# A change to a kernel

A Trainium2 kernel in raw Bass. Each change is traced through the code before it is run; then its result is given, and at the end why.

## The inputs

From the reference program:

~~~python
D_MODEL = 1024
BATCH = 1
SEQ = 256
DEPTH = 2
EXPAND = 2
D_INNER = EXPAND * D_MODEL
N_MEM = 256
EPS = 1e-6
NEG = -1e30
BIG = 1e30
POOL_WINDOWS = (2, 4, 8, 16)
POOL_WIDTH = 3 * D_INNER // 8
POOL_GROUP = POOL_WIDTH // len(POOL_WINDOWS)
RET_HEADS = 4
RET_DK = 128
RET_DV = 192
RET_CHUNK = 128
ROPE_BASE = 10000.0
MEM_HEADS = 4
MEM_DH = 128
MEM_WIDTH = MEM_HEADS * MEM_DH
NSA_HEADS = 12
NSA_KV = 2
NSA_HPG = NSA_HEADS // NSA_KV
NSA_DH = 128
CMP_BLOCK = 32
CMP_STRIDE = 16
CMP_HIDDEN = 256
SLC_BLOCK = 64
SLC_TOPK = 8
WINDOW = 512
NSA_QBLOCK = 32
REL_BUCKETS = 32
REL_MAX_DIST = 128
EVEN_SPLITS = (POOL_WIDTH, RET_HEADS * RET_DK, RET_HEADS * RET_DK, RET_HEADS * RET_DV, MEM_WIDTH, D_INNER)
ODD_SPLITS = (NSA_HEADS * NSA_DH,) + (NSA_KV * NSA_DH,) * 6 + (3 * NSA_HEADS, MEM_WIDTH, D_INNER)
EVEN_COLS = sum(EVEN_SPLITS)
ODD_COLS = sum(ODD_SPLITS)
GRID_W = 64
NA_HEADS = 8
NA_HEAD_DIM = 64
NA_WIN_ROWS = 8
NA_WIN_COLS = 16
MLA_HEADS = 8
MLA_Q_RANK = 384
def setup_inputs(seed=0):
    out = dict(first_inputs(seed))
    for name, value in second_inputs(seed + 1).items():
        if name != "x":
            out[name + "_2"] = value
    return out
def setup_inputs(seed=0):
    import zlib
    import numpy as np
    out = dict(_drawn_inputs(seed))
    spreads = {}
    factors = {'mem_norm_g': 8.0,
     'od_cmp_pe': 3.039,
     'od_cmp_b1': 8.0,
     'norm_mix_2': 7.392,
     'na_rpb_2': 6.171,
     'mla_q_norm_2': 8.0,
     'mla_kv_norm_2': 8.0,
     'norm_moe_2': 3.784,
     'norm_ple_2': 178.154,
     'norm_final_2': 181.211}
    for name, (base, spread) in spreads.items():
        noise = np.random.default_rng([zlib.crc32(name.encode()), seed]).standard_normal(out[name].shape)
        drawn = base * np.exp(spread * noise) if base else spread * noise
        out[name] = __import__('jax').numpy.asarray(drawn.astype(out[name].dtype))
    for name, factor in factors.items():
        out[name] = (out[name] * factor).astype(out[name].dtype)
    return out
~~~

## The kernel

This version passes the check below. Parts that the changes do not touch are left out, as marked.

~~~python
from contextlib import ExitStack
import numpy as np
import concourse.bass as bass
from concourse import mybir
ALU = mybir.AluOpType
ACT = mybir.ActivationFunctionType
F32 = mybir.dt.float32
AX = mybir.AxisListType.X
P = 128
T = 256
TT = T // P
D = 1024
KC = D // P
# ... lines 14 to 17 left out
RH, RDK, RDV = 4, 128, 192
HALFV = RDV // 2
MH = 4
NH, NKV, HPG = 12, 2, 6
CB, CS, NCMP = 32, 16, 15
# ... lines 23 to 28 stand in the diff
NADR, NADC = 15, 31
GRIDW = 64
MLH, MLN, MLR, MLV = 8, 64, 32, 64
QR, KVR = 384, 256
NE, CAP = 16, 32
NBIAS = 5 * NADC + GRIDW
GC_MEM, GC_EVEN, GC_ODD, GC_POOL, GC_B1, GC_L = 0, 8, 16, 24, 32, 36
GL = 29
GROWS = GC_L + LAYERS * GL
def const_arrays():
# ... lines 39 to 41 left out
    def put(name, a):
        a = np.asarray(a, np.float32).reshape(P, -1)
        at[name] = (sum(c.shape[1] for c in cols), a.shape[1])
        cols.append(a)
# ... lines 46 to 61 left out
    put("namask", np.where((kc >= start[:, None]) & (kc < start[:, None] + 16), 0.0, NEG))
# ... lines 63 to 68 stand in the diff
    dec = np.where(diff >= 0, np.exp(lg[:, None, None] * np.maximum(diff, 0)), 0.0) * RDK ** -0.5
    decay = dec.transpose(1, 0, 2).reshape(P, RH * T).astype(np.float32)
# ... lines 71 to 74 left out
    hot = np.zeros((BUCKETS + 1, 512), np.float32)
    hot[bucket, np.arange(512)] = 1.0
# ... lines 77 to 81 left out
        self.eng, self.sem, self.base, self.n, self.saved = eng, sem, 0, 0, []
    def link(self, ins):
        self.n += 1
        ins.then_inc(self.sem, 1)
        self.eng.wait_ge(self.sem, self.base + self.n)
# ... lines 87 to 108 left out
def attention(heads, fill, s="S", t="T", v="V"):
    fill = list(fill)
    take = lambda: [fill.pop(0)] if fill else []
# ... lines 112 to 115 left out
        out += [(t, h)] + take() + [(v, h)]
# ... lines 117 to 123 stand in the diff
        + [("RS", 0)] + proj("e_gate", 4) + [("RS", 1), ("RO", 0)] + proj("e_gate", 5)
        + [("RS", 2), ("RT", 0), ("RO", 1)] + proj("e_gate", 6) + proj("e_za", 1)
# ... lines 126 to 134 stand in the diff
          for e in [("NT", h)] + ([("NS", h + 1)] if h + 1 < NH else [])
# ... lines 136 to 140 left out
LAYER = (proj("naq", 0, 1) + proj("nak", 0, 1) + proj("nav", 0, 1)
# ... lines 142 to 152 stand in the diff
        k = FIRST_TASKS.index((name, i))
# ... lines 154 to 156 left out
    before = len(range(b, len(FIRST_TASKS), PBANKS))
# ... lines 158 to 165 left out
def units_of(entry):
    if entry[0] == "proj":
        name, i = entry[1:]
        n = SHARE.get(name, 1)
        return [(name, i // n)] if i % n == 0 else []
# ... lines 171 to 182 stand in the diff
    with ctx:
        def sem(name):
            return ctx.enter_context(nc.semaphore(name))
# ... lines 186 to 188 left out
        banks = [ctx.enter_context(nc.psum_tensor(f"bank{i}", [P, 512], F32)) for i in range(8)]
        scratch = nc.dram_tensor("bias_rows", [NH, 512], F32, kind="Internal").ap()
        bias_tiles = nc.dram_tensor("bias_tiles", [P, NH, BIASW], F32, kind="Internal").ap()
        rpb_rows = nc.dram_tensor("rpb_rows", [LAYERS, P, NAH, NBIAS], F32, kind="Internal").ap()
        top = [0]
        def take(words):
            top[0] += words
            assert top[0] <= WORDS, top[0]
            return top[0] - words
        def view(off, rows, *dims, start=0):
            n = int(np.prod(dims))
            v = big[start:start + rows, off:off + n]
            if len(dims) == 1:
                return v
            names = "abcd"[:len(dims)]
            return v.rearrange(f"p ({' '.join(names)}) -> p {' '.join(names)}",
                               **{c: d for c, d in zip(names, dims)})
# ... lines 206 to 210 left out
        uT = view(take(KC * T), P, KC, T)
        ncon = sum(n for _, n in at.values())
        con_at = take(ncon)
        def con(name):
            o, n = at[name]
            return big[:, con_at + o:con_at + o + n]
        ident = con("ident")
        gT_at = take(GROWS)
        gT = view(gT_at, P, GROWS)
        gl = view(take(GL), P, GL)
        peT_at = take(64)
# ... lines 222 to 228 left out
        G_at = take(20 * T)
        G = view(G_at, P, 20, T)
        memx = view(G_at, P, TT, D)
        memT_at = take(KC * T)
        memT = view(memT_at, P, KC, T)
        finalg = view(memT_at, P, D)
        lastg = view(G_at, P, D)
        arena = top[0]
# ... lines 237 to 240 left out
        e_xq, e_mk, e_mv = (view(xq_at + 1024 * i, P, *d) for i, d in enumerate([(4, T), (4, T), (TT, 512)]))
# ... lines 242 to 249 left out
        decay = view(take(RH * T), P, RH, T)
# ... lines 251 to 255 left out
        qT_at = take(NH * T)
        qT = view(qT_at, P, NH, T)
        o_xq, o_mk, o_mv = (view(qT_at + 1024 * i, P, *d) for i, d in enumerate([(4, T), (4, T), (TT, 512)]))
        ksw = view(take(2 * NKV * T), P, 2, NKV, T)
# ... lines 260 to 270 stand in the diff
        cz, ct = view(cz_at, P, 4, 32), view(cz_at + 128, P, 4, 32)
# ... lines 272 to 285 left out
        Q = view(F_at, P, TT, MLH, MLN + MLR)
# ... lines 287 to 293 left out
        ptile = view(take(512), P, TT, T)
# ... lines 295 to 305 left out
        pwb = view(B_at + 2048, P, TT, D)
# ... lines 307 to 315 stand in the diff
        rpb_out, biastile_out = sem("rpb_out"), sem("biastile_out")
        side_in = sem("side_in")
        units_in = [sem(f"unit_in{s}") for s in range(RING)]
        begun = sem("weights_begun")
        rows_clear, setup_psum, setup_sb = sem("rows_clear"), sem("setup_psum"), sem("setup_sb")
# ... lines 321 to 326 left out
        probs_ready, pT_psum, pT_ready, pv_done, pv_read = (
            sem(n) for n in ("probs_ready", "pT_psum", "pT_ready", "pv_done", "pv_read"))
        n_sc, n_read, n_max, n_exp, n_fac, n_probs, n_tp, n_pT, n_pv, n_y = (
            sem("nsa_" + n) for n in ("scores", "scores_read", "max", "exp", "factor", "probs", "pT_psum", "pT", "pv", "y"))
        qkT_psum, qkT_ready = sem("qkT_psum"), sem("qkT_ready")
# ... lines 332 to 339 stand in the diff
            sem(n) for n in ("layer_gains", "lnT_psum", "lnT_ready", "q_rope", "QT_psum", "QT_ready", "merged"))
        wout_done, x_ready = sem("wout_done"), sem("x_ready")
        rt_psum, rt_max, rt_exp, aff_ready, rtT, rank, rankT, idx_ready = (
            sem("route_" + n) for n in ("logits", "max", "exp", "aff", "affT", "rank", "rankT", "idx"))
# ... lines 344 to 347 left out
        ple_pT, ple_pTs, ple_th = sem("ple_pT_psum"), sem("ple_pT"), sem("ple_tanh")
# ... lines 349 to 363 left out
        def wait_evicted(eng, l, name, i):
            _, b, n = task_at(l, name, i)
            eng.wait_ge(evict[b], n)
# ... lines 367 to 376 left out
        def out_at(l, j):
            return j if l is None else 2 + l
# ... lines 379 to 396 left out
# ... lines 397 to 402 stand in the diff
                         o_xq=3108, o_gate=3620)
# ... lines 404 to 450 left out
            def tall_l(m, l, n, c0, cols, r0=0, rows=None):
                rows = rows or n
                load(rows_of(m, l, n, r0, rows, c0, cols).rearrange("(k p) c -> p k c", p=P), P, rows // P, cols)
            with sp.Fori(0, LAYERS) as l:
                w.enter(l, PER_LAYER)
                for unit in LAYER_UNITS:
# ... lines 457 to 463 left out
                    elif name == "wq":
# ... lines 465 to 470 stand in the diff
                        tall_l(a["w_out_2"], l, D, 0, D, OUT_ROWS[2][unit[2]][0], 256)
                with sp.Fori(0, NE) as e:
# ... lines 473 to 477 left out
                    for half in range(2):
                        for fb in range(2):
                            src = flat(a["moe_w2_2"])[bass.ds(le * D, D), half * 512:(half + 1) * 512]
# ... lines 481 to 490 stand in the diff
            sp.dma_start(lastg, bass.AP(g.tensor, 0, [[0, P], [1, D]])).then_inc(lastg_in, 16)
            sp.wait_ge(y_out, 2)
            sp.dma_start(out[0].rearrange("(t p) d -> p t d", p=P), x).then_inc(stored, 16)
            sp.wait_ge(stored, 16)
        @block.tensor
        def _(pe):
# ... lines 497 to 506 left out
                def mark(s, ins):
                    if s.first:
                        ins.then_inc(begun, 1)
                        s.first = False
                    return ins
            unit = [None]
            def tr(dst, src):
                rows = src.shape[0]
                return nc.tensor.transpose(dst, src, ident[0:rows, 0:rows])
            def norm_T(l, j):
                pe.wait_ge(u_ready, 2 * (normT_at(l, j) + 1))
                for b in range(4):
                    for k in range(2 * b, 2 * b + 2):
                        for t in range(TT):
                            ins = tr(banks[4 + b][:, (k % 2) * T + t * P:(k % 2) * T + (t + 1) * P],
                                     u[:, t, k * P:(k + 1) * P])
                    ins.then_inc(uT_psum, 1)
            def wait_uT(l, j):
                pe.wait_ge(uT_ready, 6 * (normT_at(l, j) + 1))
# ... lines 526 to 537 left out
            def project(l, name, i):
                k, b, n = task_at(l, name, i)
                if i % SHARE.get(name, 1) == 0:
# ... lines 541 to 546 stand in the diff
                elif name in ("e_mv", "o_mv"):
# ... lines 548 to 581 left out
                elif name in ("ya", "yb"):
                    src = naT if name == "ya" else mlT
                    if name == "ya" and i == 0:
                        pe.wait_ge(pv_read, att_at(l, NAH - 1) + 1)
                    if name == "yb" and i == 0:
# ... lines 587 to 594 stand in the diff
# ... lines 595 to 597 left out
            def scores(l, h, i, kind):
                bank = banks[3 + h % 2]
# ... lines 600 to 608 stand in the diff
# ... lines 609 to 634 left out
            def values(l, h, i, kind):
# ... lines 636 to 641 stand in the diff
                        v = (e_mv if kind == "e" else o_mv)[:, kt, h * P:(h + 1) * P]
# ... lines 643 to 650 left out
            def out_proj(l, j):
# ... lines 652 to 661 left out
# ... lines 662 to 667 stand in the diff
                    U = Unit()
# ... lines 669 to 681 left out
# ... lines 682 to 702 stand in the diff
# ... lines 703 to 752 left out
                    elif what == "cmp":
# ... lines 754 to 756 left out
                        for kv in range(2):
                            pe.wait_ge(c_x, kv + 1)
# ... lines 759 to 771 stand in the diff
                        for hc in range(2):
# ... lines 773 to 829 left out
            with pe.Fori(0, LAYERS) as l:
# ... lines 831 to 833 left out
                for entry in LAYER:
# ... lines 835 to 863 left out
                    elif what == "QT":
# ... lines 865 to 869 left out
                        for hh in range(2):
                            for t in range(TT):
# ... lines 872 to 879 stand in the diff
                for t in range(TT):
                    for k in range(KC):
# ... lines 882 to 887 stand in the diff
# ... lines 888 to 890 left out
# ... lines 891 to 896 stand in the diff
# ... lines 897 to 935 left out
                    for half in range(2):
                        for t in range(TT):
# ... lines 938 to 963 stand in the diff
            rows("mem_norm_g", GC_MEM, KC, 0)
# ... lines 965 to 967 left out
            for l in range(LAYERS):
                r = GC_L + l * GL
                for c, (name, n) in zip((0, 8, 16, 24, 27), (("norm_mix_2", 8), ("norm_moe_2", 8), ("norm_ple_2", 8),
# ... lines 971 to 988 stand in the diff
                act.wait_ge(norm_rstd, norm_at(l, j) + 1)
                A(u[:, 0, :], src[:, 0, :], ACT.Copy, scale=rstd[:, 0:1]).then_inc(u_ready, 1)
            def norm_out(l, j, dst, gains):
                for b in (2, 3):
                    act.wait_ge(uT_psum, 4 * normT_at(l, j) + b + 1)
                    for k in (2 * b, 2 * b + 1):
                        A(dst[:, k, :], banks[4 + b][:, (k % 2) * T:(k % 2 + 1) * T], ACT.Copy,
                          scale=gains[:, k:k + 1]).then_inc(uT_ready, 1)
            def copy(dst, src, s):
                return A(dst, src, ACT.Copy).then_inc(s, 1)
            COPY = {
# ... lines 1000 to 1015 left out
            TANH = {"o_gl": lambda i, b: (gts, b[:, :, 0:3 * NH]),
                    "ga": lambda i, b: (G[:, 2 * i:2 * i + 2, :], b),
                    "gb": lambda i, b: (G[:, 8 + 2 * i:10 + 2 * i, :], b)}
            def evacuate(l, name, i):
                bank = bank_of(l, name, i)
                b = bank[:, :].rearrange("p (t c) -> p t c", t=2)
                if name in G_OF:
                    gi = GATES.index((name, i))
                    r = G_OF[name](i)[0]
                    wait_done(act, l, name, i)
                    if gi >= 2:
                        wait_evicted(act, l, *GATES[gi - 2])
                    A(th[0:r, gi % 2], b[0:r], ACT.Tanh, scale=0.5).then_inc(tanh_ready, 1)
                elif name in COPY:
                    wait_done(act, l, name, i)
                    if name == "e_za":
                        act.wait_ge(rows_clear, 3)
                        if i:
                            act.wait_ge(pooled_ready, i)
                    dst, src = COPY[name](i, b)
                    inc_evicted(A(dst, src, ACT.Copy), l, name, i)
                elif name in TANH:
                    wait_done(act, l, name, i)
                    dst, src = TANH[name](i, b)
                    inc_evicted(A(dst, src, ACT.Tanh, scale=0.5), l, name, i)
                elif name == "wq":
                    wait_done(act, l, name, i)
                    dst = Q[:, i % 2, 4 * (i // 2):4 * (i // 2) + 4, :]
                    inc_evicted(A(dst, bank[:, 0:384].rearrange("p (h c) -> p h c", h=4), ACT.Copy), l, name, i)
                elif name == "wkv":
                    wait_done(act, l, name, i)
                    if i % 3 < 2:
                        h0 = 4 * (i // 3) + 2 * (i % 3)
                        ins = A(KT[0:MLN, h0:h0 + 2, :], b[0:MLN], ACT.Copy)
                    else:
                        ins = A(mlv[:, :, 256 * (i // 3):256 * (i // 3) + 256], b, ACT.Copy)
                    inc_evicted(ins, l, name, i)
                elif name == "pg":
                    wait_done(act, l, name, i)
                    if i >= 2:
                        act.wait_ge(x_ple, TT + 4 * l + i - 1)
                    inc_evicted(A(th[:, i % 2], b, ACT.Tanh, scale=0.5), l, name, i)
# ... lines 1058 to 1065 left out
            def copy_pT(h, i, dst):
                act.wait_ge(pT_psum, i + 1)
# ... lines 1068 to 1103 stand in the diff
                          scale=0.5).then_inc(c_ready, 1)
# ... lines 1105 to 1124 left out
            with act.Fori(0, LAYERS) as l:
# ... lines 1126 to 1133 left out
                for entry in LAYER:
# ... lines 1135 to 1142 left out
                    elif what == "QT":
                        act.wait_ge(QT_psum, 4 * l + h + 1)
# ... lines 1145 to 1155 stand in the diff
                    copy(comb, banks[7][:, T:2 * T], comb_ready)
                    act.wait_ge(up_done, 2 * m + 1)
                    A(mth, banks[5][:, 0:256], ACT.Tanh, scale=0.5).then_inc(th_ready, 1)
                    act.wait_ge(hT_psum, m + 1)
# ... lines 1160 to 1170 stand in the diff
        @block.vector
        def _(dve):
            V = nc.vector
            steps = Steps(dve, v_step)
            def norm_stats(l, j, src):
                wait_norm_src(dve, l, j)
# ... lines 1177 to 1191 stand in the diff
                    V.scalar_tensor_tensor(out=x[:, t, :], in0=x[:, t, :], scalar=rstd[:, t:t + 1], in1=g,
# ... lines 1193 to 1202 left out
            def evacuate(l, name, i):
                evacuate_task(l, name, i)
                if name in G_OF or name in ("e_rq", "e_rk", "pool", "ya"):
                    wait_evicted(dve, l, name, i)
# ... lines 1207 to 1280 left out
            def add_out(l, j):
                for c in range(4):
                    dve.wait_ge(wout_done, 4 * out_at(l, j) + c + 1)
# ... lines 1284 to 1304 stand in the diff
                    elif what == "V":
# ... lines 1306 to 1344 left out
                    elif what == "cmp":
# ... lines 1346 to 1351 stand in the diff
                                    strided(sx_at + (kv * NKV + g) * T, P, (1, CB), (CS, NCMP)),
                                    strided(peT_at + kv * CB, P, (1, CB), (0, NCMP)), ALU.add)
# ... lines 1354 to 1359 stand in the diff
                        for n in range(4):
                            dve.wait_ge(c_z, 2 * n + 2)
# ... lines 1362 to 1401 left out
            with dve.Fori(0, LAYERS) as l:
# ... lines 1403 to 1405 left out
                for entry in LAYER:
# ... lines 1407 to 1451 left out
                    elif what == "LN":
# ... lines 1453 to 1457 left out
                        V.tensor_tensor(lnq[:, 0:2, :], half(banks[5][:, :]), gb_(24, 2), ALU.mult).then_inc(ln_ready, 1)
# ... lines 1459 to 1461 left out
# ... lines 1462 to 1467 stand in the diff
# ... lines 1468 to 1491 left out
                with dve.Fori(0, NE) as e:
# ... lines 1493 to 1508 left out
                    for half in range(2):
                        for t in range(TT):
                            dve.wait_ge(scattered, 4 * m + 2 * half + t + 1)
                            xs = x[:, t, half * 512:(half + 1) * 512]
# ... lines 1513 to 1523 stand in the diff
            norm_last(LAYERS, 0, lastg, y_out)
        @block.gpsimd
        def _(pool):
# ... lines 1527 to 1533 left out
            def norm(l, j):
                pool.wait_ge(norm_ss, 2 * (norm_at(l, j) + 1))
                if l is not None:
                    stand(pool)
                steps.link(g.tensor_scalar(ms, ss, 1.0 / D, EPS, ALU.mult, ALU.add))
                g.tensor_tensor(rstd, ms, neghalf[:, 0:2], ALU.pow).then_inc(norm_rstd, 1)
            def normalise(h, i, buf):
# ... lines 1541 to 1554 stand in the diff
# ... lines 1555 to 1624 left out
    consts, at, decay, hot = const_arrays()
# ... lines 1626 to 1633 left out
~~~

## The check

Each version is built for the chip and then run in the instruction-level simulator with its race detector on. The run must end, and the outputs must be finite and agree with the reference within bounds. A version can fail by a data race, a semaphore race, a deadlock, NaN or inf, wrong values, a read of memory that it has not written, or a refusal by the build. The simulator fills memory that was never written with NaN and refuses most reads of bytes that still belong to an earlier tile.

## Change 1, to the kernel above

~~~diff
--- before.py
+++ after.py
@@ -23,6 +23,7 @@
 BUCKETS = 32
 WIN = (2, 4, 8, 16)
 PAD = 16
+CPAD = 32
 BIASW = 384
 LAYERS = 2
 NAH, NAD = 8, 64
@@ -63,6 +64,7 @@
     put("cmask", (i >= CB - 1))
     put("neghalf", np.full((P, TT * RH), -0.5))
     put("ones", np.ones((P, T)))
+    put("quad", np.tile(np.eye(32), (4, 1)))
     consts = np.concatenate(cols, axis=1).astype(np.float32)
     lg = np.log(1.0 - np.exp2(-5.0 - np.arange(RH, dtype=np.float64)))
     diff = np.arange(T)[None, :] - i[:, None]
@@ -117,7 +119,8 @@
     return out + fill
 def proj(name, *idx):
     return [("proj", name, i) for i in idx]
-EVEN = (proj("e_xq", 0, 1) + proj("e_mk", 0, 1) + proj("e_mv", 0, 1)
+EVEN = ([("norm", 0), ("normT", 0), ("norm", 1), ("uT", 0)] + proj("e_mk", 0) + [("normT", 1)]
+        + proj("e_mk", 1) + proj("e_mv", 0) + [("bias", 0), ("uT", 1)] + proj("e_xq", 0, 1) + proj("e_mv", 1)
         + attention(MH, proj("e_gate", 8, 9) + proj("e_rq", 0, 1) + proj("e_rk", 0))
         + proj("e_rk", 1) + proj("e_rv", 0) + [("qkT", i) for i in range(4)] + proj("e_rv", 1, 2)
         + proj("e_za", 0)
@@ -126,9 +129,10 @@
         + [("RS", 3), ("RT", 1), ("RO", 2)] + proj("e_gate", 7, 0) + proj("e_za", 2)
         + [("RT", 2), ("RO", 3)] + proj("e_gate", 1) + proj("e_za", 3)
         + [("RT", 3)] + proj("e_gate", 2, 3) + proj("pool", 0, 1, 2, 3) + [("out", 0)])
-ODD = (proj("o_xq", 0, 1) + proj("o_mk", 0, 1) + proj("o_mv", 0, 1)
+ODD = ([("norm", 2)] + proj("o_mk", 0, 1) + [("normT", 2)] + proj("o_mv", 0) + [("uT", 2)] + proj("o_xq", 0, 1) + proj("o_mv", 1)
        + attention(MH, proj("o_gate", 6, 7) + proj("o_kc", 0) + proj("o_vc", 0) + proj("o_ks", 0))
-       + proj("o_kw", 0) + proj("o_vs", 0) + proj("o_vw", 0) + proj("o_gl", 0) + proj("o_q", 0) + [("cmp", 0)]
+       + proj("o_kw", 0) + [("cmp", 0)] + proj("o_vs", 0) + [("cmpT", 0)] + proj("o_vw", 0) + proj("o_gl", 0)
+       + proj("o_q", 0) + [("cmpO", 0)]
        + [("NS", 0)] + proj("o_q", 1)
        + [e for h, f in enumerate([("o_gate", 0), ("o_q", 2), ("o_gate", 1), ("o_q", 3), ("o_gate", 2), ("o_q", 4),
                                    ("o_gate", 3), ("o_q", 5), ("o_gate", 4), None, ("o_gate", 5), None])
@@ -142,11 +146,11 @@
          + [(e[0], e[1]) if e[0] != "proj" else e for e in _NA[:-1]] + [("latent", 0)] + proj("gb", 0) + _NA[-1:]
          + [("LN", 0)] + proj("wq", 0, 1, 2, 3) + proj("wkv", 0, 1, 2, 3, 4, 5) + [("QT", i) for i in range(4)]
          + [(e[0], e[1] + NAH) if e[0] != "proj" else e for e in _ML]
-         + proj("yb", 0, 1, 2, 3) + [("out", 2)])
-PLE_A = [("pT", 0)] + proj("pw", 0, 1, 2, 3)
-PLE_B = proj("pg", 0, 1, 2, 3)
+         + [("pT", 0)] + proj("yb", 0, 1, 2, 3) + [("out", 2)])
+PLE_W = proj("pw", 0, 1, 2, 3)
+PLE_G = proj("pg", 0, 1, 2, 3)
 FIRST_TASKS = [e[1:] for e in EVEN + ODD if e[0] == "proj"]
-LAYER_TASKS = [e[1:] for e in LAYER + PLE_A + PLE_B if e[0] == "proj"]
+LAYER_TASKS = [e[1:] for e in LAYER + PLE_W + PLE_G if e[0] == "proj"]
 PBANKS = 3
 def task_at(l, name, i):
     if l is None:
@@ -171,12 +175,14 @@
     if entry[0] == "out":
         return [("out", entry[1], i) for i in range(len(OUT_ROWS[entry[1]]))]
     if entry[0] == "cmp":
-        return [("cmp1", i) for i in range(8)] + [("cmp2", 0)]
+        return [("cmp1", i) for i in range(8)]
+    if entry[0] == "cmpO":
+        return [("cmp2", 0)]
     return []
 FIRST_UNITS = [u for e in EVEN + ODD for u in units_of(e)]
-LAYER_UNITS = [u for e in LAYER for u in units_of(e)]
+LAYER_UNITS = [u for e in LAYER + PLE_W for u in units_of(e)]
 MOE_UNITS = 12
-PLE_UNITS = [u for e in PLE_A + PLE_B for u in units_of(e)]
+PLE_UNITS = [u for e in PLE_G for u in units_of(e)]
 PER_LAYER = len(LAYER_UNITS) + NE * MOE_UNITS + len(PLE_UNITS)
 def build(nc, a, out, at):
     ctx = ExitStack()
@@ -260,11 +266,12 @@
         vsw_at = G_at + 16 * T
         vsw = view(vsw_at, P, 2, TT, NKV * P)
         biasT_at = take(NH * BIASW)
-        sx_at = take(2944)
+        sx_at = take(3072)
         S_W = 528
         kvc = view(sx_at, P, 2, NKV, T)
         X_at = sx_at + 2 * NKV * T
-        Xc = view(X_at, P, 2, CB, NKV * NCMP)
+        Xc = view(X_at, P, 2, CB, CPAD)
+        hs = view(qT_at + 10 * T, P, 2, T)
         o_P, o_pT = view(X_at, P, 2, TT, T), view(u_at, P, 2, TT, T)
         npT = [u_at + 1024 * i for i in range(2)]
         cz_at = take(4 * 64)
@@ -307,9 +314,9 @@
         pT = view(B_at + 1536, P, TT, T)
         grow = view(arena, P, P)
         perow = view(arena + 128, 64, P)
-        table = view(arena + 256, BUCKETS + 1, NH)
-        hot = view(arena + 512, BUCKETS + 1, 512)
-        brow = view(arena + 1024, NH, 512)
+        table = view(G_at + 8 * T, BUCKETS + 1, NH)
+        hot = view(G_at + 8 * T + 16, BUCKETS + 1, 512)
+        brow = view(G_at + 10 * T + 16, NH, 512)
         consts_in, mem_in, x_in, rows_in, table_in = (sem(n) for n in ("consts_in", "mem_in", "x_in", "rows_in", "table_in"))
         decay_in, biasrow_out, biasT_in, finalg_in, lastg_in = (
             sem(n) for n in ("decay_in", "biasrow_out", "biasT_in", "finalg_in", "lastg_in"))
@@ -332,8 +339,8 @@
         r_sc, r_att, r_o, r_var, r_rstd, r_on, r_tp, r_y = (
             sem("ret_" + n) for n in ("scores", "att", "o", "var", "rstd", "on", "oT_psum", "y"))
         pooled_ready = sem("pooled")
-        gates_ready, c_x, c_h, c_z, c_s, c_out, c_ready = (
-            sem(n) for n in ("nsa_gates", "cmp_x", "cmp_hidden", "cmp_z", "cmp_silu", "cmp_psum", "cmp_ready"))
+        gates_ready, c_x, c_h, c_hs, c_hT, c_z, c_s, c_out, c_ready = (
+            sem(n) for n in ("nsa_gates", "cmp_x", "cmp_hidden", "cmp_hidden_sb", "cmp_hiddenT", "cmp_z", "cmp_silu", "cmp_psum", "cmp_ready"))
         nabias, lat_ss, lat_rstd, lat_ready, krr_ready = (
             sem(n) for n in ("na_bias", "latent_ss", "latent_rstd", "latent_ready", "krope_ready"))
         gl_ready, ln_psum, ln_ready, qrope, QT_psum, QT_ready, merged = (
@@ -397,6 +404,7 @@
         def _(sp):
             sp.dma_start(memx, a["mem"][0].rearrange("(t p) d -> p t d", p=P)).then_inc(mem_in, 16)
             sp.dma_start(x, a["x"][0].rearrange("(t p) d -> p t d", p=P)).then_inc(x_in, 16)
+            sp.wait_ge(rows_in, 16 * 15)
             w = Ring()
             e_off = dict(e_za=0, e_rq=768, e_rk=1280, e_rv=1792, e_xq=2560, e_gate=3072)
             o_off = dict(o_q=0, o_kc=1536, o_vc=1792, o_ks=2048, o_vs=2304, o_kw=2560, o_vw=2816, o_gl=3072,
@@ -465,6 +473,8 @@
                         tall_l(a["mla_wq_up_2"], l, QR, 384 * i, 384)
                     elif name == "wkv":
                         tall_l(a["mla_wkv_up_2"], l, KVR, 512 * i, 512)
+                    elif name == "pw":
+                        tall_l(a["ple_w_2"], l, 256, 512 * i, 512)
                     elif name in ("ya", "yb"):
                         tall_l(a["w_na_o_2"] if name == "ya" else a["w_mla_o_2"], l, 512, 512 * i, 512)
                     else:
@@ -481,10 +491,7 @@
                             load(src.rearrange("(j b p) c -> b p j c", b=2, p=P)[fb], P, 4, 512)
                     w.leave(NE)
                 for name, i in PLE_UNITS:
-                    if name == "pw":
-                        tall_l(a["ple_w_2"], l, 256, 512 * i, 512)
-                    else:
-                        tall_l(a["ple_gate_w_2"], l, D, 256 * i, 256)
+                    tall_l(a["ple_gate_w_2"], l, D, 256 * i, 256)
                 w.leave(LAYERS)
             sp.wait_ge(x_ready, 4 * (2 + LAYERS))
             g = a["norm_final_2"]
@@ -541,6 +548,8 @@
                     unit[0] = Unit()
                 if not isinstance(n, int) or n > 1:
                     pe.wait_ge(evict[b], n - 1)
+                if name in ("o_mk", "o_mv", "pw"):
+                    pe.wait_ge(x_ready, 4 * out_at(l, 2 if name == "pw" else 0) + b + 1)
                 bank, U = banks[b], unit[0]
                 if name in ("e_mk", "o_mk"):
                     ins = feat(bank, U.at(P, KC, 256), P, memT, KC)
@@ -587,8 +596,6 @@
                         pe.wait_ge(pv_read, att_at(l, NAH + MLH - 1) + 1)
                     ins = feat(bank, U.at(P, 4, 512)[:, :, (i % 2) * 256:(i % 2 + 1) * 256], P, src, 4)
                 elif name == "pw":
-                    if i == 0:
-                        pe.wait_ge(ple_pTs, l + 1)
                     ins = tok(bank, U.at(P, 2, 512), 256, pT, 2, (i % 2) * 256)
                 elif name == "pg":
                     ins = tok(bank, U.at(P, KC, 256), 256, uT, KC)
@@ -600,9 +607,9 @@
                 if not isinstance(i, int) or i >= 2:
                     pe.wait_ge(exp_done, 2 * (i - 1))
                 if kind == "e" and h == 0:
-                    wait_evicted(pe, None, "e_mk", 0), wait_evicted(pe, None, "e_mk", 1), wait_evicted(pe, None, "e_mv", 1)
-                if kind == "o" and h == 0:
-                    wait_evicted(pe, None, "o_mk", 0), wait_evicted(pe, None, "o_mk", 1), wait_evicted(pe, None, "o_mv", 1)
+                    pe.wait_ge(setup_sb, 3)
+                if kind in "eo" and h % 2 == 0:
+                    wait_evicted(pe, None, kind + "_mk", h // 2), wait_evicted(pe, None, kind + "_xq", h // 2)
                 if kind == "na" and h == 0:
                     for nm in ("nak", "nav"):
                         for c in range(2):
@@ -636,6 +643,8 @@
                 pe.wait_ge(pT_ready, i + 1)
                 if not isinstance(i, int) or i >= 1:
                     pe.wait_ge(pv_read, i)
+                if kind in "eo" and h % 2 == 0:
+                    wait_evicted(pe, None, kind + "_mv", h // 2)
                 n, p0 = P, 0
                 for kt in range(TT):
                     if kind in "eo":
@@ -662,6 +671,7 @@
                 if j == 2:
                     pe.wait_ge(exp_done, 2 * att_at(l, NAH + MLH))
                     pe.wait_ge(merged, 4 * (l + 1))
+                    pe.wait_ge(ple_pTs, l + 1)
                 src = G
                 n = len(OUT_ROWS[j])
                 for i, (_, rows) in enumerate(OUT_ROWS[j]):
@@ -682,21 +692,21 @@
             pe.wait_ge(rows_in, 16 * 15)
             tr(banks[3][:, 0:P], grow)
             tr(banks[3][:, P:P + 64], perow).then_inc(setup_psum, 1)
-            pe.wait_ge(table_in, 32)
-            mm(banks[7][0:NH, :], table, hot, start=True, stop=True).then_inc(setup_psum, 1)
-            pe.wait_ge(setup_sb, 3)
-            norm_T(None, 0)
-            norm_T(None, 1)
             for j, plan in enumerate((EVEN, ODD)):
                 kind = "eo"[j]
                 P_, _ = (e_P, e_pT) if j == 0 else (o_P, o_pT)
-                if j == 1:
-                    norm_T(None, 2)
-                wait_uT(None, 1 + j)
                 for entry in plan:
                     what, h = entry[0], entry[1]
                     if what == "proj":
                         project(None, *entry[1:])
+                    elif what == "normT":
+                        norm_T(None, h)
+                    elif what == "uT":
+                        wait_uT(None, h)
+                    elif what == "bias":
+                        pe.wait_ge(table_in, 32)
+                        pe.wait_ge(setup_sb, 2)
+                        mm(banks[3][0:NH, :], table, hot, start=True, stop=True).then_inc(setup_psum, 1)
                     elif what == "S":
                         scores(None, h, h + MH * j, kind)
                     elif what == "T":
@@ -759,13 +769,20 @@
                             for part in range(4):
                                 U = Unit()
                                 wv = U.at(P, KC, 256)
-                                for hc in range(2):
-                                    for k in range(KC):
-                                        ins = U.mark(mm(banks[3 + 2 * kv + hc][:, 0:30], wv[:, k, hc * P:(hc + 1) * P],
-                                                        Xc[:, kv, part * KC + k, :], start=part == 0 and k == 0,
-                                                        stop=part == 3 and k == KC - 1))
-                                    if part == 3:
-                                        ins.then_inc(c_h, 1)
+                                for k in range(KC):
+                                    cg = k % 4
+                                    ins = U.mark(mm(banks[3 + kv][32 * cg:32 * cg + 32, 0:256],
+                                                    Xc[:, kv, part * KC + k, :], wv[:, k, :],
+                                                    start=part == 0 and k < 4, stop=part == 3 and k >= 4))
+                            ins.then_inc(c_h, 1)
+                    elif what == "cmpT":
+                        for kv in range(2):
+                            pe.wait_ge(c_hs, kv + 1)
+                            for hc in range(2):
+                                ins = mm(banks[5][:, (2 * kv + hc) * CPAD:(2 * kv + hc + 1) * CPAD],
+                                         hs[:, kv, hc * P:(hc + 1) * P], con("quad"), start=True, stop=True)
+                        ins.then_inc(c_hT, 1)
+                    elif what == "cmpO":
                         U = Unit()
                         wv = U.at(P, 4, P)
                         pe.wait_ge(c_s, 4)
@@ -872,8 +889,15 @@
                                 ins = tr(banks[5 + h % 2][0:MLN + MLR, hh * T + t * P:hh * T + (t + 1) * P],
                                          Q[:, t, 2 * h + hh, :])
                         ins.then_inc(QT_psum, 1)
+                    elif what == "pT":
+                        for k in range(2):
+                            for t in range(TT):
+                                ins = tr(banks[3][:, k * T + t * P:k * T + (t + 1) * P], ptile[:, t, k * P:(k + 1) * P])
+                        ins.then_inc(ple_pT, 1)
                     elif what == "out":
                         out_proj(l, 2)
+                for entry in PLE_W[:2]:
+                    project(l, *entry[1:])
                 norm_T(l, 1)
                 wait_uT(l, 1)
                 pe.wait_ge(side_in, 48 * (l + 1))
@@ -882,6 +906,8 @@
                         ins = mm(banks[4][:, t * NE:(t + 1) * NE], uT[:, k, t * P:(t + 1) * P], rw[:, k, :],
                                  start=k == 0, stop=k == KC - 1)
                 ins.then_inc(rt_psum, 1)
+                for entry in PLE_W[2:]:
+                    project(l, *entry[1:])
                 pe.wait_ge(aff_ready, l + 1)
                 for t in range(TT):
                     ins = tr(banks[5][0:NE, t * P:(t + 1) * P], aff[:, t, :])
@@ -891,6 +917,8 @@
                 for t in range(TT):
                     ins = tr(banks[5][:, T + t * NE:T + (t + 1) * NE], tk[4][:, t * P:(t + 1) * P])
                 ins.then_inc(rankT, 1)
+                for _, name, i in PLE_W[-3:]:
+                    wait_evicted(pe, l, name, i)
                 pe.wait_ge(idx_ready, l + 1)
                 stand(pe)
                 with pe.Fori(0, NE) as e:
@@ -938,26 +966,16 @@
                             mm(banks[2 * t + half][:, :], comb[:, t * P:(t + 1) * P], ob[:, half * 512:(half + 1) * 512],
                                start=True, stop=True).then_inc(scattered, 1)
                     w.leave(NE)
-                for k in range(2):
-                    for t in range(TT):
-                        ins = tr(banks[4][:, k * T + t * P:k * T + (t + 1) * P], ptile[:, t, k * P:(k + 1) * P])
-                ins.then_inc(ple_pT, 1)
-                pe.wait_ge(x_acc, 4 * NE * (l + 1))
-                for entry in PLE_A[1:]:
-                    project(l, *entry[1:])
                 norm_T(l, 2)
                 wait_uT(l, 2)
-                for entry in PLE_B:
+                for entry in PLE_G:
                     project(l, *entry[1:])
                 w.leave(LAYERS)
         @block.scalar
         def _(act):
             A = nc.scalar.activation
             act.dma_start(big[:, con_at:con_at + ncon], a["consts"]).then_inc(consts_in, 16)
-            act.dma_start(decay.rearrange("p h t -> p (h t)"), a["decay"]).then_inc(decay_in, 16)
             act.wait_ge(rows_clear, 2)
-            act.dma_start(table[0:BUCKETS], a["rel_bias"]).then_inc(table_in, 16)
-            act.dma_start(hot, a["hot"]).then_inc(table_in, 16)
             def rows(name, r0, n, off, w=P):
                 src = bass.AP(a[name].tensor, off, [[w, n], [1, w]])
                 act.dma_start(grow[r0:r0 + n, 0:w], src).then_inc(rows_in, 16)
@@ -971,18 +989,9 @@
                                                              ("mla_q_norm_2", 3), ("mla_kv_norm_2", 2))):
                     rows(name, r + c, n, l * n * P)
             act.dma_start(perow, a["od_cmp_pe"][0].rearrange("v l d -> (v l) d")).then_inc(rows_in, 16)
-            rpb = a["na_rpb_2"]
-            for l in range(LAYERS):
-                for half in range(2):
-                    src = bass.AP(rpb.tensor, l * (NAH * NADR * NADC) + (5 - half) * NADC + 15,
-                                  [[NADR * NADC, NAH], [-1, GRIDW], [1, NBIAS]])
-                    act.dma_start(rpb_rows[l, half * GRIDW:(half + 1) * GRIDW].rearrange("c h n -> h c n"),
-                                  src).then_inc(rpb_out, 16)
-            act.wait_ge(setup_sb, 3)
-            act.dma_start(scratch, brow).then_inc(biasrow_out, 16)
-            act.wait_ge(biasrow_out, 16)
-            src = bass.AP(scratch.tensor, P - 1, [[512, NH], [-1, P], [1, BIASW]])
-            act.dma_start(bias_tiles.rearrange("p h n -> h p n"), src).then_inc(biastile_out, 16)
+            act.dma_start(table[0:BUCKETS], a["rel_bias"]).then_inc(table_in, 16)
+            act.dma_start(hot, a["hot"]).then_inc(table_in, 16)
+            act.dma_start(decay.rearrange("p h t -> p (h t)"), a["decay"]).then_inc(decay_in, 16)
             def norm_in(l, j, src):
                 wait_norm_src(act, l, j)
                 A(u[:, 0, :], src[:, 0, :], ACT.Square, accum_out=ss[:, 0:1]).then_inc(norm_ss, 1)
@@ -1068,36 +1077,56 @@
                 if not isinstance(i, int) or i >= 2:
                     act.wait_ge(pv_done, i - 1)
                 copy(dst[:, h % 2].rearrange("p t c -> p (t c)"), banks[5 + h % 2][:, :], pT_ready)
-            norm_in(None, 0, memx)
-            norm_out(None, 0, memT, gT[:, GC_MEM:])
-            norm_in(None, 1, x)
-            norm_out(None, 1, uT, gT[:, GC_EVEN:])
+            NORM = {0: (memx, memT, gT[:, GC_MEM:]), 1: (x, uT, gT[:, GC_EVEN:]), 2: (x, uT, gT[:, GC_ODD:])}
             for j, plan in enumerate((EVEN, ODD)):
                 P_, pT_ = (e_P, e_pT) if j == 0 else (o_P, o_pT)
-                if j == 1:
-                    norm_in(None, 2, x)
-                    act.wait_ge(biastile_out, 16)
-                    act.dma_start(view(biasT_at, P, NH, BIASW), bias_tiles).then_inc(biasT_in, 16)
-                    norm_out(None, 2, uT, gT[:, GC_ODD:])
                 for entry in plan:
                     what, h = entry[0], entry[1]
                     if what == "proj":
                         evacuate(None, *entry[1:])
+                    elif what == "norm":
+                        norm_in(None, h, NORM[h][0])
+                        if h == 2:
+                            act.wait_ge(biastile_out, 16)
+                            act.dma_start(view(biasT_at, P, NH, BIASW), bias_tiles).then_inc(biasT_in, 16)
+                    elif what == "normT":
+                        if h == 0:
+                            act.wait_ge(setup_sb, 2)
+                        norm_out(None, h, *NORM[h][1:])
+                    elif what == "bias":
+                        act.wait_ge(setup_sb, 3)
+                        act.dma_start(scratch, brow).then_inc(biasrow_out, 16)
+                        rpb = a["na_rpb_2"]
+                        for l in range(LAYERS):
+                            for half in range(2):
+                                src = bass.AP(rpb.tensor, l * (NAH * NADR * NADC) + (5 - half) * NADC + 15,
+                                              [[NADR * NADC, NAH], [-1, GRIDW], [1, NBIAS]])
+                                act.dma_start(rpb_rows[l, half * GRIDW:(half + 1) * GRIDW]
+                                              .rearrange("c h n -> h c n"), src).then_inc(rpb_out, 16)
                     elif what == "S":
                         exps(h, h + MH * j, P_, P ** -0.5, True)
                     elif what == "T":
                         copy_pT(h, h + MH * j, pT_)
                     elif what == "qkT":
+                        if h == 0:
+                            act.wait_ge(biasrow_out, 16)
+                            src = bass.AP(scratch.tensor, P - 1, [[512, NH], [-1, P], [1, BIASW]])
+                            act.dma_start(bias_tiles.rearrange("p h n -> h p n"), src).then_inc(biastile_out, 16)
                         act.wait_ge(qkT_psum, h + 1)
                         dst = (rqT if h < 2 else rkT)[:, 2 * (h % 2):2 * (h % 2) + 2, :]
                         copy(dst, banks[5 + h % 2][:, :].rearrange("p (h c) -> p h c", h=2), qkT_ready)
                     elif what == "cmp":
+                        for kv in range(2):
+                            act.wait_ge(c_h, kv + 1)
+                            copy(hs[:, kv, :], banks[3 + kv][:, 0:256], c_hs)
+                    elif what == "cmpT":
+                        act.wait_ge(c_hT, 1)
                         for n in range(4):
-                            act.wait_ge(c_h, n + 1)
-                            A(cz[:, n, 0:30], banks[3 + n][:, 0:30], ACT.Identity,
+                            A(cz[:, n, 0:30], banks[5][:, n * CPAD:n * CPAD + 30], ACT.Identity,
                               bias=gT[:, GC_B1 + n:GC_B1 + n + 1]).then_inc(c_z, 1)
                             act.wait_ge(c_z, 2 * n + 1)
                             A(ct[:, n, 0:30], cz[:, n, 0:30], ACT.Tanh, scale=0.5).then_inc(c_z, 1)
+                    elif what == "cmpO":
                         act.wait_ge(c_out, 1)
                         A(kcmp[:, 0:30], banks[7][:, 0:30], ACT.Copy, scale=0.5).then_inc(c_ready, 1)
                         A(vcmp, banks[7][0:NCMP, P:3 * P].rearrange("p (g c) -> p g c", g=2), ACT.Copy,
@@ -1145,11 +1174,15 @@
                         copy(QT[:, 2 * h:2 * h + 2, :],
                              banks[5 + h % 2][0:MLN + MLR, :].rearrange("p (h c) -> p h c", h=2), QT_ready)
                 norm_in(l, 1, x)
+                for entry in PLE_W[:2]:
+                    evacuate(l, *entry[1:])
                 norm_out(l, 1, uT, gl[:, 8:])
                 act.wait_ge(rt_max, l + 1)
                 for t in range(TT):
                     A(aff[:, t, :], banks[4][:, t * NE:(t + 1) * NE], ACT.Exp, bias=rt[:, t:t + 1],
                       accum_out=rt[:, 2 + t:3 + t]).then_inc(rt_exp, 1)
+                for entry in PLE_W[2:]:
+                    evacuate(l, *entry[1:])
                 with act.Fori(0, NE) as e:
                     m = l * NE + e
                     act.wait_ge(gathered, 2 * m + 2)
@@ -1160,11 +1193,9 @@
                     copy(hT, banks[7][:, 0:256], hT_ready)
                     act.wait_ge(down_done, 2 * m + 1)
                     copy(ob[:, 0:512], banks[5][:, :], ob_ready)
-                for entry in PLE_A[1:]:
-                    evacuate(l, *entry[1:])
                 norm_in(l, 2, x)
                 norm_out(l, 2, uT, gl[:, 16:])
-                for entry in PLE_B:
+                for entry in PLE_G:
                     evacuate(l, *entry[1:])
             wait_norm_src(act, LAYERS, 0)
             A(u[:, 0, :], x[:, 0, :], ACT.Square, accum_out=ss[:, 0:1]).then_inc(norm_ss, 1)
@@ -1177,15 +1208,19 @@
                 V.tensor_tensor_reduce(out=u[:, 1, :], in0=src[:, 1, :], in1=src[:, 1, :], scale=1.0, scalar=0.0,
                                        op0=ALU.mult, op1=ALU.add, accum_out=ss[:, 1:2]).then_inc(norm_ss, 1)
                 dve.wait_ge(norm_rstd, norm_at(l, j) + 1)
-            def norm(l, j, src, dst, gains):
+            def norm_rows(l, j, src):
                 norm_stats(l, j, src)
                 V.tensor_scalar(u[:, 1, :], src[:, 1, :], rstd[:, 1:2], None, ALU.mult).then_inc(u_ready, 1)
+            def norm_cols(l, j, dst, gains):
                 for b in (0, 1):
                     dve.wait_ge(uT_psum, 4 * normT_at(l, j) + b + 1)
                     V.tensor_tensor(dst[:, 2 * b:2 * b + 2, :], banks[4 + b][:, :].rearrange("p (k c) -> p k c", k=2),
                                     gains[:, 2 * b:2 * b + 2].unsqueeze(2).broadcast_to([P, 2, T]),
                                     ALU.mult).then_inc(uT_ready, 1)
                 dve.wait_ge(uT_ready, 6 * (normT_at(l, j) + 1))
+            def norm(l, j, src, dst, gains):
+                norm_rows(l, j, src)
+                norm_cols(l, j, dst, gains)
             def norm_last(l, j, g, signal):
                 norm_stats(l, j, x)
                 for t in range(TT):
@@ -1284,21 +1319,25 @@
                     xs = x[:, c // 2, (c % 2) * 512:(c % 2 + 1) * 512]
                     done(dve, V.scalar_tensor_tensor(out=xs, in0=banks[c][:, :], scalar=0.5, in1=xs, op0=ALU.mult,
                                                      op1=ALU.add), x_ready, 4 * out_at(l, j) + c + 1)
-            dve.wait_ge(setup_psum, 1)
-            V.tensor_copy(gT, banks[3][:, 0:GROWS]).then_inc(setup_sb, 1)
-            V.tensor_copy(view(peT_at, P, 64), banks[3][:, P:P + 64]).then_inc(setup_sb, 1)
-            dve.wait_ge(setup_psum, 2)
-            V.tensor_copy(brow, banks[7][0:NH, :]).then_inc(setup_sb, 1)
-            dve.wait_ge(setup_sb, 3)
-            norm(None, 0, memx, memT, gT[:, GC_MEM:])
-            norm(None, 1, x, uT, gT[:, GC_EVEN:])
+            NORM = {0: (memx, memT, gT[:, GC_MEM:]), 1: (x, uT, gT[:, GC_EVEN:]), 2: (x, uT, gT[:, GC_ODD:])}
             for j, plan in enumerate((EVEN, ODD)):
-                if j == 1:
-                    norm(None, 2, x, uT, gT[:, GC_ODD:])
                 for entry in plan:
                     what, h = entry[0], entry[1]
                     if what == "proj":
                         evacuate(None, *entry[1:])
+                    elif what == "norm":
+                        norm_rows(None, h, NORM[h][0])
+                        if h == 0:
+                            dve.wait_ge(setup_psum, 1)
+                            V.tensor_copy(gT, banks[3][:, 0:GROWS]).then_inc(setup_sb, 1)
+                            V.tensor_copy(view(peT_at, P, 64), banks[3][:, P:P + 64]).then_inc(setup_sb, 1)
+                            dve.wait_ge(setup_sb, 2)
+                    elif what == "normT":
+                        norm_cols(None, h, *NORM[h][1:])
+                    elif what == "bias":
+                        dve.wait_ge(setup_psum, 2)
+                        V.tensor_copy(brow, banks[3][0:NH, :]).then_inc(setup_sb, 1)
+                        dve.wait_ge(setup_sb, 3)
                     elif what == "S":
                         smax(h, h + MH * j, P ** -0.5)
                         recip(h, h + MH * j)
@@ -1346,6 +1385,7 @@
                         dve.wait_ge(pT_psum, 2 * MH)
                         for kv in range(2):
                             wait_evicted(dve, None, ("o_kc", "o_vc")[kv], 0)
+                            steps.link(V.memset(Xc[:, kv, :, NKV * NCMP:], 0.0))
                             for g in range(NKV):
                                 ins = V.tensor_tensor(
                                     Xc[:, kv, :, g * NCMP:(g + 1) * NCMP],
@@ -1354,6 +1394,7 @@
                                 if g == 0:
                                     steps.link(ins)
                             done(dve, ins, c_x, kv + 1)
+                    elif what == "cmpO":
                         wait_evicted(dve, None, "o_gl", 0)
                         steps.link(V.tensor_scalar(gts, gts, 0.5, 0.5, ALU.mult, ALU.add))
                         steps.link(V.tensor_scalar(gts[:, 0, 0:NH], gts[:, 0, 0:NH], con("cmask"), None, ALU.mult))
@@ -1462,6 +1503,10 @@
                         V.tensor_copy(KT[MLN:MLN + MLR], banks[6][0:MLR, T:2 * T].unsqueeze(1)
                                       .broadcast_to([MLR, MLH, T])).then_inc(ln_ready, 1)
                         dve.wait_ge(ln_ready, 4 * (l + 1))
+                    elif what == "pT":
+                        dve.wait_ge(ple_pT, l + 1)
+                        V.tensor_copy(pT, banks[3][:, :].rearrange("p (k c) -> p k c", k=2)).then_inc(ple_pTs, 1)
+                        dve.wait_ge(ple_pTs, l + 1)
                     elif what == "out":
                         add_out(l, 2)
                 norm(l, 1, x, uT, gl[:, 8:])
@@ -1513,11 +1558,8 @@
                             V.tensor_tensor(xs, banks[2 * t + half][:, :], xs, ALU.add).then_inc(x_acc, 1)
                             dve.wait_ge(x_acc, 4 * m + 2 * half + t + 1)
                     steps.leave(NE)
-                dve.wait_ge(ple_pT, l + 1)
-                V.tensor_copy(pT, banks[4][:, :].rearrange("p (k c) -> p k c", k=2)).then_inc(ple_pTs, 1)
-                dve.wait_ge(ple_pTs, l + 1)
                 norm(l, 2, x, uT, gl[:, 16:])
-                for entry in PLE_B:
+                for entry in PLE_G:
                     evacuate(l, *entry[1:])
                 steps.leave(LAYERS)
             dve.wait_ge(lastg_in, 16)
@@ -1541,14 +1583,12 @@
                 pool.wait_ge(recip_done, i + 1)
                 g.tensor_tensor(buf[:, h % 2], buf[:, h % 2], rsum[:, h % 2, :].unsqueeze(2).broadcast_to([P, TT, T]),
                                 ALU.mult).then_inc(probs_ready, 1)
-            norm(None, 0)
-            norm(None, 1)
             for j, plan in enumerate((EVEN, ODD)):
-                if j == 1:
-                    norm(None, 2)
                 for entry in plan:
                     what, h = entry[0], entry[1]
-                    if what == "T":
+                    if what == "norm":
+                        norm(None, h)
+                    elif what == "T":
                         normalise(h, h + MH * j, e_P if j == 0 else o_P)
                     elif what == "RO":
                         pool.wait_ge(r_var, h + 1)
~~~

### Trace

1. Hunks in order.
 - Constants: `CPAD = 32`, and a const `quad` of 32 columns.
 - Plans: the setup norms become entries `norm`, `normT`, `uT`, `bias`. `cmp` splits into `cmp`, `cmpT`, `cmpO`. `pT` moves before `yb`, and `pw` moves ahead of the experts.
 - Units: `cmp2` moves to `cmpO`; `pw` joins `LAYER_UNITS`.
 - Buffers: `sx_at` takes 3072, `Xc` is padded, `hs` lies on `qT`, and `table`, `hot`, `brow` move into G.
 - Semaphores: `c_hs` and `c_hT` are new.
 - SP: a wait on `rows_in`, and `pw` loads moved.
 - PE: `x_ready` waits in `project`, finer waits in `scores` and `values`, a `ple_pTs` wait in `out_proj`, bias matmul on bank 3, cmp on banks 3 and 4, cmpT on bank 5, pT on bank 3.
 - ACT, DVE, Pool: matching moves, plus a memset of the `Xc` padding.

2. Spaces. `X_at = sx_at + 1024`; `Xc` holds 2*32*32 = 2048 words, so 3072 is exact. `quad` adds 32 words, since `put` reshapes [128,32] to 32 columns. Total growth is under 1 KiB per partition. In G, `memx` takes words 0..2047, `table` 2048..2059, `hot` 2064..2575, `brow` 2576..3087. These are disjoint.

3. Does a gate write G while `brow` is still being sent out? `brow` touches slots 10 to 12. The plan puts `e_gate` 8 and 9 in attention, then 4 onward after `qkT`. With 20 slots and ten tasks of two, 8 and 9 fit slots 16..19, although the `G_OF` line is left out. ACT runs `act.wait_ge(biasrow_out, 16)` at `qkT` 0, before its tanh for `e_gate` 4, and the gate product follows that tanh. This closes on the printed order.

4. Setup order. PE waits `rows_in` 240, transposes into bank 3, then `normT` 0 waits `u_ready`. DVE does `norm_rows` 0, waits `setup_psum` 1, copies gT and peT, and waits `setup_sb` 2. ACT waits `setup_sb` 2 before using gT. PE `uT` 0 waits `uT_ready` 6, so banks 4..7 are free before `normT` 1. Is `u` overwritten by norm 1 during norm 0's transposes? ACT `norm_out` has waited `uT_psum` 4, and DVE ends `norm_cols` on `uT_ready` 6, which includes ACT's four increments. No overwrite occurs.

5. Bias. PE waits `table_in` 32 and `setup_sb` 2, so both readers of bank 3 are done. DVE copies `brow` at `setup_psum` 2. ACT starts the DMA after `setup_sb` 3. PE's first score, in the same bank, waits `setup_sb` 3. Every engine meets `bias` at the same plan position, so no cycle forms: the table DMAs precede it on ACT, and SP's new wait needs only the row DMAs.

6. Finer waits. `scores` at h = 0 and 2 waits for `mk` and `xq` tasks 0 and 1; each task covers 256 columns, two heads. `values` does the same with `mv`. Heads 1 and 3 inherit the waits in PE order.

7. ODD start. `o_mk` 0 and 1 and `o_mv` 0 run before the norm finishes. `out_proj` leaves banks 0..3 read by `add_out`; `pe.wait_ge(x_ready, 4 * out_at(l, 0) + b + 1)` waits for bank b's reader, value b+1 at l None. Their destinations reuse the arena, but ACT passes `norm_in(None, 2)`, held on the residual source, before evacuating `o_mk`.

8. New cmp. Stationary is `Xc` [128,32], moving is `wv[:, k]` [128,256], output 32 partitions at 32*cg. On trn2 the Trainium skill's PSUM page says `first_mm` clears a bank only on the written quadrants, so k = 0..3 of part 0 each start their own quadrant. k = 4..7 and later parts accumulate; part 3 stops at k = 4..7. All 128 x 256 cells are written. The last matmul carries `c_h`; the skill's tensor page says matmuls complete in program order even across tiles, so the other quadrants are covered.

9. `cmpT`: out[m,n] is the sum over p of hs[p,m]*quad[p,n], and quad repeats the identity four times, which adds the four partial sums. Columns (2*kv+hc)*32 match ACT's n*CPAD, and bias index n matches. Padding is zeroed after the `pT_psum` 8 wait, so `o_P` aliasing `Xc` is finished; columns 30 and 31 are thus finite.

10. Does `hs` destroy live data? Words 2560..3071 of qT are token tile 1 of `o_mv` and heads 10 and 11. PE's V matmuls precede cmp, so `c_h` follows them. `o_q` 5, the natural writer of heads 10 and 11, is issued after `cmpT` on PE. Banks 3 and 4 have their scores consumed before V, since V waits `pT_ready`; bank 5 likewise. Bank 3's next user follows PE's `c_s` 4 wait, which follows `c_z`, `c_hT` and `c_hs`.

11. Counts: `cmp` consumes 2*4 = 8 units, `cmpO` one, and SP loads in the same list order. Only moves occur in the layer; `PER_LAYER` keeps its total. `LAYER_TASKS` still has `pw` then `pg`, so banks are unchanged.

12. `pT` and `pw`. Bank 3 is free after the last V of the MLA heads; DVE copies it, and `out_proj` waits `ple_pTs` before reusing bank 3. `pw` 0 and 1 wait on `x_ready` for their bank. ACT evacuates them between `norm_in` and `norm_out`, matching PE; `pw` 2 and 3 come after the router matmul and the exps. PE waits for the last three evictions before expert scatters use banks 0..3. `pwb` must now survive the expert loop and `pT` must not land on live MLA data; `B_at` and the layouts of the other buffers there are left out.

13. `ptile` read. The printed `side_in` wait of 48 comes after the new `pT` transposes, while formerly it came first. Is the load ordered? The loader and other `side_in` waits are left out. Three DMAs share the semaphore, and no other visible one fits the load of `rpb_rows`; if that is one of the three, the neighbourhood bias must already wait for 48 before the heads, which would order `ptile` too. The printed lines do not settle it.

14. Weighing: every printed chain closes. The riskiest new access is the early `ptile` transpose, with the B-region lifetimes next; both depend on unprinted lines and neither shows a fault in print. `hs` over `o_mv` is closed by PE order and `act.wait_ge(c_h, kv + 1)`. The forecast is a pass, with an unordered access as the main alternative.

Verdict before the run: it passes the check (chance of passing: 66 in 100).

### Result

The version passed the check.

## Why change 1 passed

A near version failed with a data race:

~~~text
PsumBankConflict: PSUM bank conflict (core 0): DVE READ(bank1) and the earlier PE WRITE(bank1) both use PSUM bank 1, partitions 0-31, and nothing orders them: the earlier instruction is PE instruction #655 and engine DVE is only synchronized with PE instructions through #645.
Prior Instruction I-1398 :  PE Matmult out=[dt.float32@bank1_set:[[512, 128], [1, 256]]] in=[dt.float32@big_set+15236:[[28500, 128], [1, 256]], dt.float32@ring_set+5888:[[24576, 128], [1, 128]]] start_tensor_calc=False stop_tensor_calc=True tile_size=(128, 128) tile_position=(0, 0) 
[cut]
~~~

From that version to this one:

~~~diff
--- before.py
+++ after.py
@@ -549,4 +549,6 @@
                 if not isinstance(n, int) or n > 1:
                     pe.wait_ge(evict[b], n - 1)
+                if name in ("o_mk", "o_mv", "pw"):
+                    pe.wait_ge(x_ready, 4 * out_at(l, 2 if name == "pw" else 0) + b + 1)
                 bank, U = banks[b], unit[0]
                 if name in ("e_mk", "o_mk"):
@@ -595,5 +597,4 @@
                     ins = feat(bank, U.at(P, 4, 512)[:, :, (i % 2) * 256:(i % 2 + 1) * 256], P, src, 4)
                 elif name == "pw":
-                    pe.wait_ge(x_ready, 4 * out_at(l, 2) + b + 1)
                     ins = tok(bank, U.at(P, 2, 512), 256, pT, 2, (i % 2) * 256)
                 elif name == "pg":
~~~

It could most easily have broken at the start of `ODD`. The change puts `proj("o_mk", 0, 1)` before `("uT", 2)` and drops the `wait_uT(None, 1 + j)` that stood ahead of the plan. That wait had held PE behind the norm, and so behind `add_out`, which reads `banks[c]` for c = 0..3. The remaining `evict[b]` wait counts projection evictions only.

This version adds `if name in ("o_mk", "o_mv", "pw"):` with `pe.wait_ge(x_ready, 4 * out_at(l, 2 if name == "pw" else 0) + b + 1)`. For `o_mk` that is b + 1, the value reached once DVE has finished with bank b.

The near version had this wait only in the `pw` branch. Its message names a DVE read and an earlier PE write of bank 1, with DVE synchronized only through PE #645 while the write is #655. The pair is likely `add_out` at c = 1 and `o_mk` 0: the printed plan has 31 tasks before `o_mk` 0, and 31 mod `PBANKS` is 1, if banks rotate by task. The write has 128 partitions and 256 columns, which fits one 128-feature block of that task.

The rule is in the message and the PSUM page: two engines on one bank and quadrant must be ordered.

On a chip. No chip run of this version is shown, and a pass in the simulator leaves that open.

The trace in hindsight. The forecast was right. Step 7 decided it: the `x_ready` wait with value b + 1 is the line the near version lacked for `o_mk` and `o_mv`. Recounted: `brow` at words 2576..3087 of G, `hs` at 2560..3071 of `qT`, eight `cmp1` units, three side loads for 48. Step 3 rested on a guessed slot map behind `G_OF`; step 10 on `o_q` 5 writing heads 10 and 11; steps 12 and 13 on unprinted layouts and loads. The pass settles, for the simulator, the doubts about `ptile`, `pT` and `pwb`; it shows no unordered access there. Step 13's inference about the bias load stays unconfirmed.

To carry over. When a projection is moved ahead of a wait that also ordered it after another engine's read of its PSUM bank, check that something still orders it after that read, such as a wait on that reader's own semaphore; an eviction count for the projections before an output matmul does not cover that matmul's reader.
